# A change to a kernel

A Trainium2 kernel in raw Bass. Each change is traced through the code before it is run; then its result is given, and at the end why.

## The inputs

From the reference program:

~~~python
D_MODEL = 1024
BATCH = 1
SEQ = 512
DEPTH = 1
EPS = 1e-6
CONV_WIDTH = D_MODEL
CONV_K = 3
GDN_HEADS = 8
GDN_DK = 128
GDN_DV = 128
GDN_CONV_K = 4
GDN_CHUNK = 64
GDN_QK = GDN_HEADS * GDN_DK
GDN_VW = GDN_HEADS * GDN_DV
D_FF = 256 * ((8 * D_MODEL // 3 + 255) // 256)
FFN_CONV_K = 3
IN_SPLITS = (CONV_WIDTH, CONV_WIDTH, CONV_WIDTH, GDN_QK, GDN_QK, GDN_VW, GDN_VW, GDN_HEADS, GDN_HEADS, D_MODEL, D_MODEL)
IN_WIDTH = sum(IN_SPLITS)
CHUNK = 64
HEAD_DIM = 64
POOL_WINDOWS = (2, 4, 8, 16)
POOL_WIDTH = D_MODEL // 4
POOL_GROUP = POOL_WIDTH // len(POOL_WINDOWS)
DSA_WIDTH = 3 * D_MODEL // 8
DSA_HEADS = DSA_WIDTH // HEAD_DIM
FOX_WIDTH = 3 * D_MODEL // 8
FOX_HEADS = FOX_WIDTH // HEAD_DIM
MIX_WIDTH = POOL_WIDTH + DSA_WIDTH + FOX_WIDTH
IDX_HEADS = 8
IDX_DIM = 32
DSA_TOPK_MAX = 256
DSA_QBLOCK = 32
FOX_QBLOCK = 128
RMS_EPS = 1e-6
IN_COLS = 2 * POOL_WIDTH + 4 * DSA_WIDTH + IDX_HEADS * IDX_DIM + IDX_DIM + IDX_HEADS + 4 * FOX_WIDTH + FOX_HEADS
def setup_inputs(seed=0):
    out = dict(first_inputs(seed))
    for name, value in second_inputs(seed + 1).items():
        if name != "x":
            out[name + "_2"] = value
    return out
def setup_inputs(seed=0):
    import zlib
    import numpy as np
    out = dict(_drawn_inputs(seed))
    spreads = {}
    factors = {'gdn_norm_g': 7.622, 'norm_ffn_g': 3.721, 'norm_g_2': 5.373, 'final_g_2': 2.808}
    for name, (base, spread) in spreads.items():
        noise = np.random.default_rng([zlib.crc32(name.encode()), seed]).standard_normal(out[name].shape)
        drawn = base * np.exp(spread * noise) if base else spread * noise
        out[name] = __import__('jax').numpy.asarray(drawn.astype(out[name].dtype))
    for name, factor in factors.items():
        out[name] = (out[name] * factor).astype(out[name].dtype)
    return out
~~~

## The kernel

This version passes the check below. Parts that the changes do not touch are left out, as marked.

~~~python
from contextlib import ExitStack
import concourse.bass as bass
from concourse import mybir
P = 128
F32 = mybir.dt.float32
F32R = mybir.dt.float32r
ALU = mybir.AluOpType
ACT = mybir.ActivationFunctionType
AX_X = mybir.AxisListType.X
ds = bass.ds
T = 512
TC = T // P
D = 1024
KD = D // P
HEADS = 8
FF = 2816
FB = FF // P
EPS = 1e-6
NEG = -1.0e30
A_BG, A_CG, A_XV, A_Q, A_K, A_V, A_Z = (i * D for i in range(7))
A_AB = 7 * D
A_GA = A_AB + 2 * HEADS
A_GB = A_GA + D
H_HI, H_LO = 0, KD
YA_HI, YA_LO = 2 * KD, 3 * KD
YB_HI, YB_LO = 4 * KD, 5 * KD
MIX_HI, MIX_LO = 2 * KD, 3 * KD
FF_CUT = (12, 10)
FF_HI, FF_LO = 2 * KD, 4 * KD
SLOTS_A = 4 * KD
C_G, C_NEGE, C_E, C_BETA, C_BKD, C_EL = (TC * i for i in range(6))
N_COL = 6 * TC
N_TAP = 3 * 4 + 3
R_MIX_G = 0
R_CONV_A = 8
R_CONV_G = 32
R_FFN_G = 128
R_CONV_F = 136
R_FIN_G = R_CONV_F + 3 * 2 * FB
R_G2 = R_FIN_G + 8
R_PSC = R_G2 + 8
R_GDN_G = R_PSC + 2
R_END = R_GDN_G + 1
PAR_DMAS = 13
HX = 6
GROUPS = HX
IDX_HEADS = 8
TOPK = 128
FILL, TAKEN = -3.0e38, -3.3e38
B_PV, B_PG, B_DQ, B_DK, B_DV, B_DG, B_IQ = 0, 256, 512, 896, 1280, 1664, 2048
B_IK, B_IW, B_FQ, B_FK, B_FV, B_FG, B_FF = 2304, 2336, 2344, 2728, 3112, 3496, 3880
B_END = B_FF + HX
SEL_AT = [P * c * (c + 1) // 2 for c in range(TC + 1)]
Z_UNITS = ([("thin", 0, 0), ("iq", 0, B_IQ), ("iq", 1, B_IQ + P)]
# ... lines 55 to 58 left out
W_ORDER = (5, 6, 7, 2, 3, 4, 0, 1)
MASKED = -3.0e38
def readers():
    n = {"act": 0, "dve": 0}
    out = []
    for what, _, _ in Z_UNITS:
        who = "dve" if what == "k" else "act"
        n[who] += 1
        out.append((who, n[who]))
    return out
Z_READER = readers()
def reads_of(what):
    return [count for (name, _, _), (_, count) in zip(Z_UNITS, Z_READER) if name == what]
Q_READ, V_READ, G_READ, PV_READ, PG_READ = (reads_of(w) for w in ("q", "v", "g", "pv", "pg"))
# ... lines 73 to 102 left out
        for _, e in sorted(todo[slot], key=lambda x: x[0]):
# ... lines 104 to 107 left out
    def __init__(self, eng, sem):
        self.eng, self.sem, self.base, self.n = eng, sem, 0, 0
    def link(self, ins):
        ins.then_inc(self.sem, 1)
        self.n += 1
        self.eng.wait_ge(self.sem, self.base + self.n)
    def enter(self, i, per):
        self.at, self.base, self.n, self.per = self.base + self.n, self.base + self.n + i * per, 0, per
    def leave(self, turns):
        assert self.n == self.per, (self.n, self.per)
        self.base, self.n = self.at + turns * self.per, 0
def hybrid_block_kernel(nc, x, norm_mix_g, w_in, conv_a_w, gdn_conv_w, gdn_A_log, gdn_dt_bias, gdn_norm_g,
                        w_a_out, w_b_out, w_o, norm_ffn_g, w_up, ffn_conv_w, w_down, norm_final_g,
                        w_in_2, norm_g_2, pool_w_2, pool_scale_2, fox_bf_2, w_out_2, final_g_2, out):
    with ExitStack() as ctx:
        def sb(name, shape, dt=F32):
            return ctx.enter_context(nc.sbuf_tensor(name, shape, dt))
        def sem(name):
            return ctx.enter_context(nc.semaphore(name))
# ... lines 127 to 130 left out
        xT = sb("xT", [P, KD, T])
# ... lines 132 to 135 left out
        cx = sb("cx", [P, T])
        ca = sb("ca", [P, T])
        zs = sb("zs", [P, T])
        Kt = sb("Kt", [P, TC, P])
        Vt = sb("Vt", [P, TC, P])
        KT = sb("KT", [P, TC, P])
        QT = sb("QT", [P, TC, P])
        dec = sb("dec", [P, TC, P])
        LT = sb("LT", [P, TC, P])
        AT = sb("AT", [P, TC, P])
# ... lines 146 to 148 left out
        S = sb("S", [P, P])
# ... lines 150 to 153 left out
        ones = sb("ones", [P, P])
# ... lines 155 to 159 left out
        par = sb("par", [P, R_END])
# ... lines 161 to 174 left out
        guard = nc.sbuf_tensor("act_b", [P, 2 * KD, T], F32R)
# ... lines 176 to 186 left out
        def slot(n):
            return act_a[:, n, :] if n < SLOTS_A else act_b[:, n - SLOTS_A, :]
        def flat(t):
            return t[:].rearrange("p c j -> p (c j)")
        def ring(g, what):
            return gate[:, 4 * (g % 2) + what, :]
# ... lines 193 to 202 left out
        gb = ctx.enter_context(nc.psum_tensor("gb", [P, 4, T], F32))
        gd = ctx.enter_context(nc.psum_tensor("gd", [P, 4, T], F32))
        xin = gate[:].rearrange("p (c a) t -> p c (a t)", c=TC)
        prow = Kt[:].rearrange("p c j -> p (c j)")
        def wide(ap):
            return ap.unsqueeze(2).to_broadcast([P, TC, P])
        def over(ap):
            return ap.unsqueeze(1).to_broadcast([P, TC, P])
        def halved(ap, l, right=0):
            w = 2 << l
            v = ap.rearrange("p (b j) -> p b j", j=2 * w)
            return v[:, :, right * w:right * w + w]
        def bank(t):
            return t.rearrange("p (c j) -> p c j", c=TC)
        raw_landed = [sem(f"raw_landed{i}") for i in range(4)]
# ... lines 218 to 220 left out
        out_read = sem("out_read")
# ... lines 222 to 232 left out
        xsq_ready = sem("xsq_ready")
        xsq_used = sem("xsq_used")
        xss_ready = sem("xss_ready")
        xr_ready = sem("xr_ready")
        xrb_ready = sem("xrb_ready")
        xrb_kept = sem("xrb_kept")
        hn_ready = sem("hn_ready")
# ... lines 240 to 304 left out
        mix_lo = sem("mix_lo")
# ... lines 306 to 350 left out
        def blocks(w):
            return w[0].rearrange("(k p) n -> p k n", p=P)
        w_in_v, w_a_v, w_b_v, w_o_v = blocks(w_in), blocks(w_a_out), blocks(w_b_out), blocks(w_o)
        w_up_v, w_dn_v = blocks(w_up), blocks(w_down)
        N_AB = 0
        N_B = 1
        N_C1 = N_B + 8 * HEADS
        N_C2 = N_C1 + KD
        N_D = N_C2 + 2 * KD
        N_UP = [N_D + KD, 0]
        N_DN = [N_UP[0] + 2 * FF_CUT[0], 0]
        N_UP[1] = N_DN[0] + 2 * KD
        N_DN[1] = N_UP[1] + 2 * FF_CUT[1]
        N_Z = N_DN[1] + 2 * KD
        N_W = N_Z + len(Z_UNITS)
        POOL_SPLITS = range(N_Z + 9, N_Z + 20)
        plan = schedule()
        R_C2 = KD
        R_D = R_C2 + KD
        R_UP = [R_D + KD, R_D + KD + FF_CUT[0] + KD]
        R_DN = [R_UP[0] + FF_CUT[0], R_UP[1] + FF_CUT[1]]
        B_COLS = (A_Q, A_K, A_V, A_CG, A_XV, A_BG, A_GA, A_Z)
# ... lines 373 to 375 left out
            def load(n, i, src, k=KD):
                if not isinstance(n, int) or n >= 4:
                    sp.wait_ge(split_ready, n - 3)
                dst = raw[:, i % 4, 0:k * P].rearrange("p (k n) -> p k n", k=k)
                sp.dma_start(dst, src).then_inc(raw_landed[i % 4], 16)
# ... lines 381 to 403 left out
            def column(less):
                return ds(sp.snap(past) + less, P)
            def head_loads(h):
                for s in range(8):
                    load(N_B + 8 * h + s, N_B + s, w_in_v[:, :, column(B_COLS[s] - 3 * P)])
                sp.reg_add(past, past, P)
# ... lines 410 to 464 left out
        def _(pe):
            def unit(n, i, b, k0, rhs_hi, rhs_lo, kn=KD, first=True, last=True, parts=1, ready=None, high=None):
                pe.wait_ge(split_ready, n + 1)
                todo = []
                for k in range(kn):
                    hi = whi[:, i % 2, k * P:k * P + P]
                    lo = wlo[:, i % 2, k * P:k * P + P]
                    a, c = slot(rhs_hi + k0 + k), slot(rhs_lo + k0 + k)
                    todo += [(hi, a), (lo, a), (hi, c)]
                each = len(todo) // parts
                for m, (l, r) in enumerate(todo):
                    if high and m % 3 == 0:
                        pe.wait_ge(high[0], high[1] + m // 3 + 1)
                    if ready and m % 3 == (2 if high else 0):
                        pe.wait_ge(ready[0], ready[1] + m // 3 + 1)
                    ins = pe.matmul(gb[:, b, :], l, r, start=(first and m == 0), stop=(last and m == len(todo) - 1))
                    if m == len(todo) - 1:
                        ins.then_inc(unit_done, 1)
                    if (m + 1) % each == 0:
                        yield
            def whole(*a, **k):
                for _ in unit(*a, **k):
                    pass
            def norm_sum(n, ring, start, stop, bank=0):
                pe.wait_ge(xsq_ready, n + 1)
                pe.matmul(gd[:, bank, :], ones[:], (cx, ca)[ring][:], start=start, stop=stop).then_inc(xsq_used, 1)
            def norm_spread(norm, banks=(1,)):
                pe.wait_ge(xr_ready, norm + 1)
                for i, b in enumerate(banks):
                    for c in range(TC):
                        ins = pe.matmul(gd[:, b, c * P:c * P + P], rr[:, 4 + i, c:c + 1].to_broadcast([P, P]), ident[:],
                                        start=True, stop=True)
                ins.then_inc(xrb_ready, 1)
            pe.wait_ge(masks_ready, 1)
            for k in range(KD):
# ... lines 500 to 506 left out
                if k == 1:
                    pe.wait_ge(masks_ready, 2)
                if k:
                    norm_sum(k - 1, (k - 1) % 2, k == 1, False)
            pe.wait_ge(par_landed, 16 * PAR_DMAS)
            for r in range((R_END + P - 1) // P):
                m = min(P, R_END - r * P)
                ins = pe.transpose(gd[:, 1, r * P:r * P + m], prow[0:m, r * P:r * P + P], ident[0:m, 0:m])
            ins.then_inc(par_turned, 1)
            norm_sum(KD - 1, 1, False, True)
            pe.wait_ge(par_ready, 1)
            norm_spread(0)
            whole(N_AB, N_AB, 3, 0, H_HI, H_LO, ready=(h_ready, 0), high=(hn_hi, 0))
# ... lines 520 to 653 left out
            for j in range(KD):
                if j < 4:
                    pe.wait_ge((cg_ready, ya_ready, ga_ready, z_ready)[j], HEADS)
                else:
                    pe.wait_ge(out_read, j - 3)
                u = unit(N_C1 + j, N_C1 + j, j % 4, 0, YA_HI, YA_LO, parts=4)
                for m in range(4):
# ... lines 661 to 667 left out
            with pe.Fori(0, KD // 2) as i:
                for q in range(2):
                    pe.wait_ge(out_read, 2 * i + (R_C2 + q - 1))
                    whole(N_C2 + 4 * i + 2 * q, N_C2 + 2 * q, 2 * q, 0, H_HI, H_LO)
                    pe.wait_ge(yb_lo, HEADS)
                    whole(N_C2 + 4 * i + 2 * q + 1, N_C2 + 2 * q + 1, 2 * q + 1, 0, YB_HI, YB_LO)
            for j in range(KD):
                pe.wait_ge(out_read, R_D + (j - 3 if j >= 4 else -1 if j < 2 else 0))
                u = unit(N_D + j, N_D + j, j % 4, 0, MIX_HI, MIX_LO, parts=2, ready=(mix_lo, 0) if j == 0 else None)
                next(u)
                if j:
                    norm_sum(KD + j - 1, (j - 1) % 2, j == 1, False)
                for _ in u:
                    pass
            norm_sum(2 * KD - 1, 1, False, True)
            norm_spread(1)
            def down(f, i, sums=False):
                kh = FF_CUT[f] // 2
                for q in range(2):
                    pe.wait_ge(out_read, 2 * i + (R_DN[f] + q - 1))
                    for s in range(2):
                        if s == 0:
                            pe.wait_ge(up_lo, f * FF_CUT[0] + kh)
                        whole(N_DN[f] + 4 * i + 2 * q + s, N_DN[f] + 2 * q + s, q,
                              s * kh, FF_HI, FF_LO, kn=kh, first=(s == 0), last=(s == 1),
                              ready=(up_lo, f * FF_CUT[0] + kh) if q == 0 and s == 1 else None)
                        if sums and s == 0 and not (isinstance(i, int) and i == 0 and q == 0):
                            stream_sums(2 * i + q - 1)
            def stream_sums(j):
                peeled = isinstance(j, int)
                for i, b in ((0, 0), (1, 2)):
                    norm_sum(2 * j + (2 * KD + i), i, peeled and j == 0, peeled and j == KD - 1, b)
            for f in range(2):
                with pe.Fori(0, FF_CUT[f] // 2) as i:
                    for q in range(2):
                        pe.wait_ge(out_read, 2 * i + (R_UP[f] + q - 1))
                        for s in range(2):
                            if s:
                                pe.wait_ge(out_read, R_UP[f])
                            whole(N_UP[f] + 4 * i + 2 * q + s, N_UP[f] + 2 * q + s, 2 * q + s, 0, H_HI, H_LO,
                                  ready=(h_ready, KD) if f == q == s == 0 else None,
                                  high=(hn_hi, KD) if f == q == s == 0 else None)
                if f == 0:
                    with pe.Fori(0, KD // 2) as i:
                        down(f, i)
                else:
                    down(f, 0, sums=True)
                    with pe.Fori(1, KD // 2) as i:
                        down(f, i, sums=True)
            stream_sums(KD - 1)
            norm_spread(2, (1, 3))
            def beside(e):
                what = e[0]
# ... lines 721 to 725 left out
                elif what == "cum_f":
                    pe.wait_ge(f_ready, 1)
                    pe.matmul(gd[:, 3, 0:HX * TC], triu[:], sm[:, 0, 0:HX * TC], start=True, stop=False)
                    pe.matmul(gd[:, 3, 0:HX * TC], ones[:], sm[:, 1, 0:HX * TC], start=False, stop=True).then_inc(f_cum, 1)
                elif what == "turn_f":
                    pe.wait_ge(f_tok, 1)
# ... lines 732 to 734 left out
                elif what == "score":
# ... lines 736 to 739 left out
                    pe.matmul(gd[:, n % 2, 0:(c + 1) * P], iq[h // 4][:, c * P:c * P + P], ikz[h % 4][:, 0:(c + 1) * P],
                              start=True, stop=True).then_inc(score_done, 1)
                elif what == "turn_v":
                    g = e[1]
# ... lines 744 to 810 left out
            def place(c, half):
                b = 2 * c + half
                return gb[:, b, :] if b < 4 else gd[:, b - 4, :]
# ... lines 814 to 839 left out
        def _(sc):
            own = Steps(sc, act_order)
            def split(n, i, k=KD):
                sc.wait_ge(raw_landed[i % 4], (n + 4 - i % 4) * 4)
                if not isinstance(n, int) or n >= 2:
                    sc.wait_ge(unit_done, n - 1)
                sc.activation(whi[:, i % 2, 0:k * P], raw[:, i % 4, 0:k * P], ACT.Copy).then_inc(hi_ready, 1)
            def norm_square(n, ring, src, gain=1.0):
                if not isinstance(n, int) or n >= 2:
                    sc.wait_ge(xsq_used, n - 1)
                sc.activation((cx, ca)[ring][:], src, ACT.Square, scale=gain).then_inc(xsq_ready, 1)
            def norm_split(norm):
                for k in range(KD):
                    sc.wait_ge(hn_ready, KD * norm + k + 1)
                    sc.activation(act_a[:, H_HI + k, :], (qc, kc, vc)[k % 3][:], ACT.Copy).then_inc(hn_hi, 1)
            for k in range(KD):
                sc.wait_ge(x_turned, k + 1)
                sc.activation(xT[:, k, :], gd[:, 2 + k % 2, :], ACT.Copy).then_inc(xT_ready, 1)
                sc.wait_ge(xT_ready, k + 1)
                norm_square(k, k % 2, xT[:, k, :])
            split(N_AB, N_AB)
            split(N_B, N_B)
            norm_split(0)
            sc.wait_ge(unit_done, 1)
            sc.activation(Yb[:].rearrange("p c j -> p (c j)"), gb[:, 3, :], ACT.Copy).then_inc(ab_ready, 1)
            sc.wait_ge(abt_ready, 1)
            sc.activation(sm[:, 3, 0:32], sm[:, 2, 0:32], ACT.Exp, scale=-1.0)
            sc.activation(sm[:, 3, 32:64], sm[:, 2, 32:64], ACT.Exp, scale=-1.0)
            sc.activation(sm[:, 4, 0:HEADS], rows8[:, 0:HEADS], ACT.Exp).then_inc(ab_exp, 1)
            split(N_B + 1, N_B + 1)
            def decay_exps():
                sc.wait_ge(gcum_sb, 1)
                sc.activation(sm[:, 8, 0:32], sm[:, 5, 0:32], ACT.Exp)
                sc.activation(sm[:, 9, 0:32], sm[:, 6, 0:32], ACT.Exp)
                sc.activation(sm[:, 10, 0:32], sm[:, 7, 0:32], ACT.Exp).then_inc(cols_exp, 1)
            def step(g, h):
                if g == 0:
                    for i, dst in ((0, Ti), (1, Ui)):
                        sc.wait_ge(kq_turned, 2 * h + 1 + i)
                        sc.activation(dst[:], bank(gd[:, i, :]), ACT.Square).then_inc(sq_ready, 1)
                elif g == 2:
                    sc.wait_ge(arg_ready, h + 1)
                    sc.activation(dec[:], dec[:], ACT.Exp).then_inc(dec_ready, 1)
                elif g == 3:
                    for i, dst in ((0, KT), (1, QT)):
                        sc.wait_ge(back_done, 2 * h + 1 + i)
                        sc.activation(dst[:], bank(gd[:, i, :]), ACT.Copy,
                                      scale=(1.0, float(P) ** -0.5)[i]).then_inc(kt_ready, 1)
                elif g == 33:
                    sc.wait_ge(v_turned, h + 1)
                    if not (isinstance(h, int) and h == 0):
                        sc.wait_ge(yb_lo, h)
                    sc.activation(Vt[:], bank(gd[:, 1, :]), ACT.Copy).then_inc(vtok_ready, 1)
                elif g == 6:
                    sc.wait_ge(u_turned, h + 1)
# ... lines 895 to 932 left out
            def second_half(h, s):
                if s < 3:
                    sc.wait_ge(conv_done, 3 * h + s + 1)
                    dst = (qc, kc, vc)[s]
                    sc.activation(dst[:], dst[:], ACT.Silu).then_inc(conv_silu, 1)
                elif s == 5:
                    sc.wait_ge(ya_ready, h + 1)
                    sc.activation(act_a[:, ds(h + YA_HI, 1), :].rearrange("p a t -> p (a t)"), ca[:],
                                  ACT.Copy).then_inc(ya_hi, 1)
# ... lines 942 to 978 left out
            with sc.Fori(0, KD // 2) as i:
                for q in range(2):
                    sc.wait_ge(unit_done, N_C2 + 4 * i + 2 * q + 1)
                    sc.activation((qc, kc)[q][:], gb[:, 2 * q, :], ACT.Tanh, scale=0.5).then_inc(gb_tanh, 1)
                    split(N_C2 + 4 * i + 2 * q + 2, N_C2 + 2 * q + 2)
                    sc.wait_ge(mix_ready, 2 * i + q + 1)
                    sc.activation(act_a[:, ds(2 * i + (MIX_HI + q), 1), :].rearrange("p a t -> p (a t)"), (qc, kc)[q][:],
                                  ACT.Copy, scale=0.5).then_inc(mix_hi, 1)
                    split(N_C2 + 4 * i + 2 * q + 3, N_C2 + 2 * q + 3)
            for j in range(KD):
                if j < KD - 1:
                    split(N_D + j + 2, N_D + j + 2)
                sc.wait_ge(out_read, R_D + j + 1)
                norm_square(KD + j, j % 2, xT[:, j, :])
            split(N_D + KD + 1, N_D + KD + 1)
            norm_split(1)
            for f in range(2):
                with sc.Fori(0, FF_CUT[f] // 2) as i:
                    for q in range(2):
                        for s in range(2):
# ... lines 999 to 1005 left out
                            if s == 0:
                                sc.wait_ge(up_conv, j + 1)
                                sc.activation(dst[:], dst[:], ACT.Silu).then_inc(up_silu, 1)
                            else:
                                sc.wait_ge(up_ready, j + 1)
                                sc.activation(act_a[:, ds(2 * i + (FF_HI + q), 1), :].rearrange("p a t -> p (a t)"),
                                              (qc, vc)[q][:], ACT.Copy).then_inc(up_hi, 1)
                with sc.Fori(0, KD // 2) as i:
                    for s in range(4):
                        split(N_DN[f] + 4 * i + s + 2, N_DN[f] + s + 2)
                        if f and s % 2:
                            q = s // 2
                            sc.wait_ge(out_read, 2 * i + (R_DN[1] + q + 1))
                            xj = xT[:, ds(2 * i + q, 1), :].rearrange("p a t -> p (a t)")
                            norm_square(4 * i + (2 * KD + 2 * q), 0, xj)
                            norm_square(4 * i + (2 * KD + 2 * q + 1), 1, xj, par[:, ds(2 * i + (R_FIN_G + q), 1)])
            sc.wait_ge(xrb_ready, 3)
            sc.activation(flat(Vt), gd[:, 1, :], ACT.Copy).then_inc(xrb_kept, 1)
            norm_split(2)
            sc.wait_ge(pads_ready, 1)
            def z_out(u):
# ... lines 1027 to 1029 left out
                if what == "thin":
                    for i in range(4):
                        sc.activation(ikz[i][32 * i:32 * i + 32, :], src[0:32, :], ACT.Copy)
                    sc.activation(flat(iwff), src, ACT.Copy).then_inc(z_read, 1)
                elif what == "iq":
                    sc.activation(iq[g], src, ACT.Copy).then_inc(z_read, 1)
# ... lines 1036 to 1042 left out
                elif what == "q":
                    sc.wait_ge(s_done, TC * 2 * (g - 1))
                    sc.activation(ring(g, 0), src, ACT.Copy, scale=0.125).then_inc(z_read, 1)
                elif what == "v":
                    if g:
# ... lines 1048 to 1063 left out
            def mixed(i, k):
                sc.wait_ge(ot_ready, i + 1)
                sc.activation(act_a[:, MIX_HI + k, :], ot[:], ACT.Copy).then_inc(m_hi, 1)
            def beside(e):
                what = e[0]
                if what == "turn_iw":
                    sc.wait_ge(iw_split, 1)
                    sc.activation(sm[:, 3, 0:HX * TC], sm[:, 2, 0:HX * TC], ACT.Exp, scale=-1.0).then_inc(f_exp, 1)
                elif what == "turn_f":
                    sc.wait_ge(f_turned, 1)
                    sc.activation(frow[:, 0, :], gd[0:HX, 2, :], ACT.Copy)
                    sc.activation(frow[:, 1, :], gd[0:HX, 2, :], ACT.Copy, scale=-1.0).then_inc(f_rows, 1)
                elif what == "score":
                    _, n, c, h = e
                    if n >= 2:
                        sc.wait_ge(relu_used, n - 1)
                    sc.wait_ge(score_done, n + 1)
                    sc.activation(relu[n % 2][:, 0:(c + 1) * P], gd[:, n % 2, 0:(c + 1) * P], ACT.Relu).then_inc(relu_ready, 1)
                elif what == "turn_v":
                    g = e[1]
                    sc.wait_ge(v_turn_done, g + 1)
                    if g == 1:
                        sc.wait_ge(xT_norm, KD)
                    if g >= 2:
                        sc.wait_ge(pv_done, 2 * (g - 1))
                    sc.activation(flat(vt[g % 2]), gd[:, 2, :], ACT.Copy).then_inc(v_ready, 1)
                elif what == "s":
                    _, c, t = e
                    n = TC * t + c
                    sc.wait_ge(max_ready, n + 1)
                    if n >= TC:
                        sc.wait_ge(p_turned, n - TC + 1)
                    elif n == 2:
                        sc.wait_ge(relu_used, (TC - 1) * IDX_HEADS)
                    w = (c + 1) * P
                    sc.activation(prob[c][:, 0:w], gd[:, c % 2, 0:w], ACT.Exp, bias=small[:, 8 + c:9 + c], scale=-1.0,
                                  accum_out=small[:, 12 + c:13 + c]).then_inc(exp_ready, 1)
                elif what == "t":
                    _, c, t = e
                    n = TC * t + c
                    sc.wait_ge(p_turned, n + 1)
                    if t and c == 0:
                        sc.wait_ge(pv_done, t)
                    sc.activation(pT[:, 0:c + 1, c * P:c * P + P],
                                  gd[:, 2, 0:(c + 1) * P].rearrange("p (j q) -> p j q", q=P), ACT.Copy).then_inc(pT_ready, 1)
                elif what == "pv":
                    t = e[2]
                    if t % 2:
                        mixed(t // 2, (5, 6, 7, 2, 3, 4)[t // 2])
# ... lines 1113 to 1136 left out
        def _(dve):
            own = Steps(dve, dve_order)
            link = own.link
            def split(n, i, k=KD):
                if isinstance(n, int) and n in POOL_SPLITS:
                    return
                dve.wait_ge(hi_ready, n + 1)
                if isinstance(n, int) and n - 1 in POOL_SPLITS:
                    dve.wait_ge(split_ready, n)
                dve.tensor_tensor(wlo[:, i % 2, 0:k * P], raw[:, i % 4, 0:k * P],
                                  whi[:, i % 2, 0:k * P].bitcast(F32), ALU.subtract).then_inc(split_ready, 1)
            def log1p(e, s, t, out_):
                link(dve.tensor_scalar(s, e, 2.0, None, ALU.add))
                link(dve.reciprocal(s, s))
                link(dve.tensor_tensor(s, s, e, ALU.mult))
                link(dve.tensor_tensor(t, s, s, ALU.mult))
                link(dve.tensor_scalar(out_, t, 1.0 / 17, None, ALU.mult))
                for c in range(15, 1, -2):
                    link(dve.scalar_tensor_tensor(out_, out_, 1.0 / c, t, ALU.add, ALU.mult))
                link(dve.scalar_tensor_tensor(out_, out_, 1.0, s, ALU.add, ALU.mult))
                link(dve.tensor_scalar(out_, out_, 2.0, None, ALU.mult))
            def sum_positions(b=0, tmp=Yb):
                link(dve.tensor_tensor(tmp[:], bank(gd[:, b, :]), over(ident[:]), ALU.mult))
                link(dve.tensor_reduce(ss[:, b // 2, :], tmp[:], AX_X, ALU.add))
            def mean_square():
                return dve.tensor_scalar(rr[:, 0, :], ss[:, 0, :], 1.0 / D, EPS, ALU.mult, ALU.add)
            def normalise(norm, g0, b=1):
                dve.wait_ge(xrb_ready, norm + 1)
                def low_part(k):
                    dve.wait_ge(hn_hi, KD * norm + k + 1)
                    dve.tensor_tensor(act_a[:, H_LO + k, :], (qc, kc, vc)[k % 3][:], act_a[:, H_HI + k, :].bitcast(F32),
                                      ALU.subtract).then_inc(h_ready, 1)
                for k in range(KD):
                    if k >= 3:
                        dve.wait_ge(h_ready, KD * norm + k - 2)
                    dve.scalar_tensor_tensor((qc, kc, vc)[k % 3][:], xT[:, k, :], par[:, g0 + k:g0 + k + 1], gd[:, b, :],
                                             ALU.mult, ALU.mult).then_inc(hn_ready, 1)
                    if k:
                        low_part(k - 1)
                low_part(KD - 1)
            dve.memset(prow[:, :], 0.0).then_inc(prow_clear, 1)
            dve.wait_ge(par_turned, 1)
            dve.tensor_copy(par[:], gd[:, 1, 0:R_END]).then_inc(par_ready, 1)
            dve.wait_ge(par_ready, 1)
            link(dve.tensor_tensor(par[:, R_G2:R_G2 + KD], par[:, R_G2:R_G2 + KD], par[:, R_FIN_G:R_FIN_G + KD], ALU.mult))
# ... lines 1182 to 1186 left out
            link(dve.tensor_copy(htaps[:, :, 12:15],
                                 par[:, R_CONV_A:R_CONV_A + 24].rearrange("p (k h) -> p h k", k=3)))
            dve.wait_ge(xsq_used, KD)
            sum_positions()
            mean_square().then_inc(xss_ready, 1)
            split(N_AB, N_AB)
            split(N_B, N_B)
            normalise(0, R_MIX_G)
            dve.wait_ge(ab_turned, 1)
            abt = bank(gd[:, 0, :])
            hct = lambda ap: ap.rearrange("p (h c) -> p h c", c=TC)
            link(dve.tensor_tensor(hct(sm[:, 1, 0:32]), abt[:, :, 0:HEADS].rearrange("p c h -> p h c"),
                                   rows8[:, HEADS:2 * HEADS].unsqueeze(2).to_broadcast([P, HEADS, TC]), ALU.add))
            link(dve.tensor_copy(hct(sm[:, 2, 32:64]), abt[:, :, HEADS:2 * HEADS].rearrange("p c h -> p h c")))
            link(dve.tensor_scalar(sm[:, 2, 0:32], sm[:, 1, 0:32], -1.0, None, ALU.mult))
            dve.tensor_tensor(sm[:, 2, 0:32], sm[:, 2, 0:32], sm[:, 1, 0:32], ALU.max).then_inc(abt_ready, 1)
            split(N_B + 1, N_B + 1)
            dve.wait_ge(ab_exp, 1)
            link(dve.tensor_scalar(sm[:, 3, 32:64], sm[:, 3, 32:64], 1.0, None, ALU.add))
            link(dve.reciprocal(sm[:, 11, 0:32], sm[:, 3, 32:64]))
# ... lines 1207 to 1295 left out
            def head_columns(h):
                if not (isinstance(h, int) and h == 0):
                    dve.wait_ge(o_ready, 4 * h)
                dve.tensor_copy(hc[:], hcols[:, ds(h, 1), :].rearrange("p a n -> p (a n)")).then_inc(hc_ready, 1)
            def filter_a(h):
                for a in range(1, 3):
                    link(dve.scalar_tensor_tensor(ca[:, a:T], cx[:, 0:T - a], hw[:, 14 - a:15 - a], ca[:, a:T],
                                                  ALU.mult, ALU.add))
# ... lines 1304 to 1356 left out
            for j in range(KD):
# ... lines 1358 to 1365 left out
                dve.scalar_tensor_tensor(gate[:, j, :], gate[:, j, :], 1.0, gb[:, j % 4, :],
                                         ALU.add, ALU.mult).then_inc(out_read, 1)
            dve.wait_ge(out_read, KD)
            split(N_C2 + 1, N_C2 + 1)
            with dve.Fori(0, KD // 2) as i:
                for q in range(2):
# ... lines 1372 to 1374 left out
                    dve.wait_ge(gb_tanh, 2 * i + q + 1)
                    dve.scalar_tensor_tensor(m[:], m[:], 1.0, gb[:, 2 * q + 1, :], ALU.add, ALU.mult).then_inc(out_read, 1)
                    dve.wait_ge(out_read, 2 * i + (R_C2 + q + 1))
                    dve.tensor_tensor(m[:], m[:], gate[:, ds(2 * i + q, 1), :].rearrange("p a t -> p (a t)"),
                                      ALU.add).then_inc(mix_ready, 1)
                    dve.wait_ge(mix_hi, 2 * i + q + 1)
                    dve.scalar_tensor_tensor(act_a[:, ds(2 * i + (MIX_LO + q), 1), :].rearrange("p a t -> p (a t)"), m[:], 0.5,
                                             act_a[:, ds(2 * i + (MIX_HI + q), 1), :].rearrange("p a t -> p (a t)").bitcast(F32),
                                             ALU.mult, ALU.subtract).then_inc(mix_lo, 1)
                    split(N_C2 + 4 * i + 2 * q + 3, N_C2 + 2 * q + 3)
            for j in range(KD):
                dve.wait_ge(unit_done, N_D + j + 1)
                dve.tensor_tensor(xT[:, j, :], xT[:, j, :], gb[:, j % 4, :], ALU.add).then_inc(out_read, 1)
                split(N_D + j + 2, N_D + j + 2)
            dve.wait_ge(xsq_used, 2 * KD)
            sum_positions()
            mean_square().then_inc(xss_ready, 1)
            normalise(1, R_FFN_G)
            for f in range(2):
                with dve.Fori(0, FF_CUT[f] // 2) as i:
                    own.enter(i, 4)
                    for q in range(2):
                        for s in range(2):
# ... lines 1398 to 1400 left out
                            for a in range(1, 3):
# ... lines 1402 to 1405 left out
                                if a == 1:
                                    link(ins)
                            ins.then_inc((up_conv, out_read)[s], 1)
                            split(N_UP[f] + 4 * i + 2 * q + s + 2, N_UP[f] + 2 * q + s + 2)
                            if s == 1:
                                g = (qc, vc)[q]
                                dve.wait_ge(up_silu, j + 1)
                                dve.wait_ge(out_read, 2 * i + (R_UP[f] + q + 1))
                                dve.tensor_tensor(g[:], g[:], dst[:], ALU.mult).then_inc(up_ready, 1)
                                dve.wait_ge(up_hi, j + 1)
                                dve.tensor_tensor(act_b[:, ds(2 * i + (FF_LO - SLOTS_A + q), 1), :].rearrange("p a t -> p (a t)"), g[:],
# ... lines 1417 to 1419 left out
                with dve.Fori(0, KD // 2) as i:
                    for q in range(2):
                        split(N_DN[f] + 4 * i + 2 * q + 2, N_DN[f] + 2 * q + 2)
                        dve.wait_ge(unit_done, N_DN[f] + 4 * i + 2 * q + 2)
                        xj = xT[:, ds(2 * i + q, 1), :].rearrange("p a t -> p (a t)")
                        dve.tensor_tensor(xj, xj, gb[:, q, :], ALU.add).then_inc(out_read, 1)
                        split(N_DN[f] + 4 * i + 2 * q + 3, N_DN[f] + 2 * q + 3)
            dve.wait_ge(xsq_used, 4 * KD)
            sum_positions(0, Yb)
            link(mean_square())
            sum_positions(2, Kt)
# ... lines 1431 to 1514 left out
            def low(i, k):
                dve.wait_ge(m_hi, i + 1)
                dve.tensor_tensor(act_a[:, MIX_LO + k, :], ot[:], act_a[:, MIX_HI + k, :].bitcast(F32),
                                  ALU.subtract).then_inc(m_lo, 1)
# ... lines 1519 to 1551 left out
            def pool_out(b):
                dve.wait_ge(pool_done, b + 1)
                dve.wait_ge(z_read, PG_READ[b])
                dve.wait_ge(m_lo, GROUPS + b)
                dve.scalar_tensor_tensor(ot[:], gb[:, (len(Z_UNITS) - 4 + b) % 4, :], par[:, R_PSC + b:R_PSC + b + 1], sg[b][:],
                                         ALU.mult, ALU.mult).then_inc(ot_ready, 1)
                low(GROUPS + b, b)
# ... lines 1559 to 1579 left out
        def _(pool):
            own = Steps(pool, pool_order)
            link = own.link
            def keep(out_, in_, pattern, base, mult, op=ALU.is_ge, fill=0.0):
                link(pool.affine_select(out=out_, in_=in_, pattern=pattern, compare_op=op, fill=fill,
                                        base=base, channel_multiplier=mult))
# ... lines 1586 to 1606 left out
            def model_norm(norm):
                pool.wait_ge(xss_ready, norm + 1)
                pool.tensor_tensor(rr[:, 4, :], rr[:, 0, :], mhalf[:, 0:TC], ALU.pow).then_inc(xr_ready, 1)
            model_norm(0)
            def rsqrt_sum(dst, src, tmp, guard):
                link(pool.tensor_tensor(tmp, src, guard[:], ALU.add))
                return pool.tensor_tensor(dst, tmp, mhalf[:, 0:TC], ALU.pow)
            def head_a(h):
                pool.wait_ge(ss_ready, 2 * h + 1)
                rsqrt_sum(rr[:, 2, :], ss[:, 0, :], rr[:, 0, :], eps_one).then_inc(r_ready, 1)
                pool.wait_ge(ss_ready, 2 * h + 2)
                rsqrt_sum(rr[:, 3, :], ss[:, 1, :], rr[:, 1, :], eps_one).then_inc(r_ready, 1)
                pool.wait_ge(hc_ready, h + 1)
                pool.wait_ge(dec_ready, h + 1)
                pool.tensor_tensor(LT[:], dec[:], wide(hc[:, C_BETA:C_BETA + TC]), ALU.mult).then_inc(decb_ready, 1)
            def head_b(h):
                pool.wait_ge(oss_ready, h + 1)
                rsqrt_sum(rr[:, 5, :], ss[:, 2, :], rr[:, 6, :], eps_head).then_inc(or_ready, 1)
# ... lines 1625 to 1628 left out
                head_a(h)
            own.leave(HEADS - 1)
            head_b(HEADS - 1)
            model_norm(1)
            pool.wait_ge(out_read, R_D)
            for i in range(4):
                ins = pool.memset(ikz[i], 0.0)
# ... lines 1636 to 1648 left out
                    for t in range(16):
                        ins = pool.memset(small[rows, 48 + 16 * g + t:49 + 16 * g + t], 1.0 / min(t + 1, window))
                    link(ins)
            pool.wait_ge(xss_ready, 3)
            pool.tensor_tensor(rr[:, 4:6, :], rr[:, 0:2, :], mhalf[:].rearrange("p (a c) -> p a c", a=2),
                               ALU.pow).then_inc(xr_ready, 1)
            pool.memset(pw[:], 0.0).then_inc(late_clear, 1)
# ... lines 1656 to 1660 left out
            def decay_rows(g):
                for i in range(2):
                    r = 64 - 64 * i
                    h = 2 * g + i
                    pool.dma_start(ring(g, i)[r + 32:r + 33, :], frow[h:h + 1, 0, :]).then_inc(f_put[g], 16)
                    pool.dma_start(ring(g, 2 + i)[r:r + 1, :], frow[h:h + 1, 1, :]).then_inc(f_put[g], 16)
            decay_rows(0)
            decay_rows(1)
            pool.wait_ge(xrb_kept, 1)
            for k in range(KD):
                pool.wait_ge(hn_ready, 2 * KD + k + 1)
                link(pool.tensor_scalar(xT[:, k, :], xT[:, k, :], par[:, R_FIN_G + k:R_FIN_G + k + 1], None, ALU.mult))
                pool.tensor_tensor(xT[:, k, :], xT[:, k, :], flat(Vt), ALU.mult).then_inc(xT_norm, 1)
            pool.wait_ge(split_ready, POOL_SPLITS[0])
            for n in POOL_SPLITS:
# ... lines 1676 to 1685 left out
_INS = ["x", "norm_mix_g", "w_in", "conv_a_w", "gdn_conv_w", "gdn_A_log", "gdn_dt_bias", "gdn_norm_g", "w_a_out",
        "w_b_out", "w_o", "norm_ffn_g", "w_up", "ffn_conv_w", "w_down", "norm_final_g", "w_in_2", "norm_g_2",
        "pool_w_2", "pool_scale_2", "fox_bf_2", "w_out_2", "final_g_2"]
def kernel(**inputs):
# ... lines 1690 to 1695 left out
    for name in _INS:
        a = _np.ascontiguousarray(inputs[name])
        arrays[f"in_{name}_dram"] = a
        args.append(nc.dram_tensor(f"in_{name}_dram", a.shape, _mybir.dt.from_np(a.dtype), kind="ExternalInput").ap())
    args.append(nc.dram_tensor("out_0_dram", (1, T, D), F32, kind="ExternalOutput").ap())
# ... lines 1701 to 1704 left out
~~~

## The check

Each version is built for the chip and then run in the instruction-level simulator with its race detector on. The run must end, and the outputs must be finite and agree with the reference within bounds. A version can fail by a data race, a semaphore race, a deadlock, NaN or inf, wrong values, a read of memory that it has not written, or a refusal by the build. The simulator fills memory that was never written with NaN and refuses most reads of bytes that still belong to an earlier tile.

## Change 1, to the kernel above

~~~diff
--- before.py
+++ after.py
@@ -233,6 +233,7 @@
         xsq_ready = sem("xsq_ready")
         xsq_used = sem("xsq_used")
         xss_ready = sem("xss_ready")
+        sq_added = sem("sq_added")
         xr_ready = sem("xr_ready")
         xrb_ready = sem("xrb_ready")
         xrb_kept = sem("xrb_kept")
@@ -485,9 +486,8 @@
             def whole(*a, **k):
                 for _ in unit(*a, **k):
                     pass
-            def norm_sum(n, ring, start, stop, bank=0):
-                pe.wait_ge(xsq_ready, n + 1)
-                pe.matmul(gd[:, bank, :], ones[:], (cx, ca)[ring][:], start=start, stop=stop).then_inc(xsq_used, 1)
+            def norm_sum(squares, start, stop, b=0):
+                return pe.matmul(gd[:, b, :], ones[:], squares, start=start, stop=stop)
             def norm_spread(norm, banks=(1,)):
                 pe.wait_ge(xr_ready, norm + 1)
                 for i, b in enumerate(banks):
@@ -507,13 +507,15 @@
                 if k == 1:
                     pe.wait_ge(masks_ready, 2)
                 if k:
-                    norm_sum(k - 1, (k - 1) % 2, k == 1, False)
+                    pe.wait_ge(xsq_ready, k)
+                    norm_sum((cx, ca)[(k - 1) % 2][:], k == 1, False).then_inc(xsq_used, 1)
             pe.wait_ge(par_landed, 16 * PAR_DMAS)
             for r in range((R_END + P - 1) // P):
                 m = min(P, R_END - r * P)
                 ins = pe.transpose(gd[:, 1, r * P:r * P + m], prow[0:m, r * P:r * P + P], ident[0:m, 0:m])
             ins.then_inc(par_turned, 1)
-            norm_sum(KD - 1, 1, False, True)
+            pe.wait_ge(xsq_ready, KD)
+            norm_sum(ca[:], False, True).then_inc(xsq_used, 1)
             pe.wait_ge(par_ready, 1)
             norm_spread(0)
             whole(N_AB, N_AB, 3, 0, H_HI, H_LO, ready=(h_ready, 0), high=(hn_hi, 0))
@@ -673,15 +675,13 @@
                     whole(N_C2 + 4 * i + 2 * q + 1, N_C2 + 2 * q + 1, 2 * q + 1, 0, YB_HI, YB_LO)
             for j in range(KD):
                 pe.wait_ge(out_read, R_D + (j - 3 if j >= 4 else -1 if j < 2 else 0))
-                u = unit(N_D + j, N_D + j, j % 4, 0, MIX_HI, MIX_LO, parts=2, ready=(mix_lo, 0) if j == 0 else None)
-                next(u)
-                if j:
-                    norm_sum(KD + j - 1, (j - 1) % 2, j == 1, False)
-                for _ in u:
-                    pass
-            norm_sum(2 * KD - 1, 1, False, True)
+                whole(N_D + j, N_D + j, j % 4, 0, MIX_HI, MIX_LO, ready=(mix_lo, 0) if j == 0 else None)
+            pe.wait_ge(sq_added, KD - 2)
+            norm_sum(zs[:], True, False)
+            pe.wait_ge(xsq_ready, 2 * KD)
+            norm_sum(ca[:], False, True).then_inc(xsq_used, 1)
             norm_spread(1)
-            def down(f, i, sums=False):
+            def down(f, i):
                 kh = FF_CUT[f] // 2
                 for q in range(2):
                     pe.wait_ge(out_read, 2 * i + (R_DN[f] + q - 1))
@@ -691,12 +691,6 @@
                         whole(N_DN[f] + 4 * i + 2 * q + s, N_DN[f] + 2 * q + s, q,
                               s * kh, FF_HI, FF_LO, kn=kh, first=(s == 0), last=(s == 1),
                               ready=(up_lo, f * FF_CUT[0] + kh) if q == 0 and s == 1 else None)
-                        if sums and s == 0 and not (isinstance(i, int) and i == 0 and q == 0):
-                            stream_sums(2 * i + q - 1)
-            def stream_sums(j):
-                peeled = isinstance(j, int)
-                for i, b in ((0, 0), (1, 2)):
-                    norm_sum(2 * j + (2 * KD + i), i, peeled and j == 0, peeled and j == KD - 1, b)
             for f in range(2):
                 with pe.Fori(0, FF_CUT[f] // 2) as i:
                     for q in range(2):
@@ -707,14 +701,15 @@
                             whole(N_UP[f] + 4 * i + 2 * q + s, N_UP[f] + 2 * q + s, 2 * q + s, 0, H_HI, H_LO,
                                   ready=(h_ready, KD) if f == q == s == 0 else None,
                                   high=(hn_hi, KD) if f == q == s == 0 else None)
-                if f == 0:
-                    with pe.Fori(0, KD // 2) as i:
-                        down(f, i)
-                else:
-                    down(f, 0, sums=True)
-                    with pe.Fori(1, KD // 2) as i:
-                        down(f, i, sums=True)
-            stream_sums(KD - 1)
+                with pe.Fori(0, KD // 2) as i:
+                    down(f, i)
+            pe.wait_ge(sq_added, 3 * (KD - 2))
+            norm_sum(zs[:], True, False)
+            norm_sum(flat(Kt), True, False, 2)
+            pe.wait_ge(xsq_ready, 4 * KD - 1)
+            norm_sum(ca[:], False, True)
+            pe.wait_ge(xsq_ready, 4 * KD)
+            norm_sum(flat(QT), False, True, 2).then_inc(xsq_used, 1)
             norm_spread(2, (1, 3))
             def beside(e):
                 what = e[0]
@@ -844,10 +839,8 @@
                 if not isinstance(n, int) or n >= 2:
                     sc.wait_ge(unit_done, n - 1)
                 sc.activation(whi[:, i % 2, 0:k * P], raw[:, i % 4, 0:k * P], ACT.Copy).then_inc(hi_ready, 1)
-            def norm_square(n, ring, src, gain=1.0):
-                if not isinstance(n, int) or n >= 2:
-                    sc.wait_ge(xsq_used, n - 1)
-                sc.activation((cx, ca)[ring][:], src, ACT.Square, scale=gain).then_inc(xsq_ready, 1)
+            def norm_square(dst, src, gain=1.0):
+                sc.activation(dst, src, ACT.Square, scale=gain).then_inc(xsq_ready, 1)
             def norm_split(norm):
                 for k in range(KD):
                     sc.wait_ge(hn_ready, KD * norm + k + 1)
@@ -856,17 +849,19 @@
                 sc.wait_ge(x_turned, k + 1)
                 sc.activation(xT[:, k, :], gd[:, 2 + k % 2, :], ACT.Copy).then_inc(xT_ready, 1)
                 sc.wait_ge(xT_ready, k + 1)
-                norm_square(k, k % 2, xT[:, k, :])
+                if k >= 2:
+                    sc.wait_ge(xsq_used, k - 1)
+                norm_square((cx, ca)[k % 2][:], xT[:, k, :])
             split(N_AB, N_AB)
             split(N_B, N_B)
             norm_split(0)
             sc.wait_ge(unit_done, 1)
             sc.activation(Yb[:].rearrange("p c j -> p (c j)"), gb[:, 3, :], ACT.Copy).then_inc(ab_ready, 1)
+            split(N_B + 1, N_B + 1)
             sc.wait_ge(abt_ready, 1)
             sc.activation(sm[:, 3, 0:32], sm[:, 2, 0:32], ACT.Exp, scale=-1.0)
             sc.activation(sm[:, 3, 32:64], sm[:, 2, 32:64], ACT.Exp, scale=-1.0)
             sc.activation(sm[:, 4, 0:HEADS], rows8[:, 0:HEADS], ACT.Exp).then_inc(ab_exp, 1)
-            split(N_B + 1, N_B + 1)
             def decay_exps():
                 sc.wait_ge(gcum_sb, 1)
                 sc.activation(sm[:, 8, 0:32], sm[:, 5, 0:32], ACT.Exp)
@@ -989,7 +984,9 @@
                 if j < KD - 1:
                     split(N_D + j + 2, N_D + j + 2)
                 sc.wait_ge(out_read, R_D + j + 1)
-                norm_square(KD + j, j % 2, xT[:, j, :])
+                if j >= 3:
+                    sc.wait_ge(sq_added, j - 2)
+                norm_square((cx, ca)[j % 2][:] if j else zs[:], xT[:, j, :])
             split(N_D + KD + 1, N_D + KD + 1)
             norm_split(1)
             for f in range(2):
@@ -1010,15 +1007,23 @@
                                 sc.wait_ge(up_ready, j + 1)
                                 sc.activation(act_a[:, ds(2 * i + (FF_HI + q), 1), :].rearrange("p a t -> p (a t)"),
                                               (qc, vc)[q][:], ACT.Copy).then_inc(up_hi, 1)
-                with sc.Fori(0, KD // 2) as i:
-                    for s in range(4):
-                        split(N_DN[f] + 4 * i + s + 2, N_DN[f] + s + 2)
-                        if f and s % 2:
-                            q = s // 2
-                            sc.wait_ge(out_read, 2 * i + (R_DN[1] + q + 1))
-                            xj = xT[:, ds(2 * i + q, 1), :].rearrange("p a t -> p (a t)")
-                            norm_square(4 * i + (2 * KD + 2 * q), 0, xj)
-                            norm_square(4 * i + (2 * KD + 2 * q + 1), 1, xj, par[:, ds(2 * i + (R_FIN_G + q), 1)])
+                if f == 0:
+                    with sc.Fori(0, KD // 2) as i:
+                        for s in range(4):
+                            split(N_DN[f] + 4 * i + s + 2, N_DN[f] + s + 2)
+                else:
+                    for j in range(KD):
+                        if j < KD - 1:
+                            for s in range(2):
+                                split(N_DN[1] + 2 * j + s + 2, N_DN[1] + 2 * j + s + 2)
+                        sc.wait_ge(out_read, R_DN[1] + j + 1)
+                        if j >= 3:
+                            sc.wait_ge(sq_added, KD - 2 + 2 * (j - 2))
+                        norm_square((cx, ca)[j % 2][:] if j else zs[:], xT[:, j, :])
+                        norm_square(flat((KT, QT)[j % 2]) if j else flat(Kt), xT[:, j, :],
+                                    par[:, R_FIN_G + j:R_FIN_G + j + 1])
+                    for s in range(2):
+                        split(N_DN[1] + 2 * KD + s, N_DN[1] + 2 * KD + s)
             sc.wait_ge(xrb_ready, 3)
             sc.activation(flat(Vt), gd[:, 1, :], ACT.Copy).then_inc(xrb_kept, 1)
             norm_split(2)
@@ -1192,6 +1197,7 @@
             split(N_AB, N_AB)
             split(N_B, N_B)
             normalise(0, R_MIX_G)
+            split(N_B + 1, N_B + 1)
             dve.wait_ge(ab_turned, 1)
             abt = bank(gd[:, 0, :])
             hct = lambda ap: ap.rearrange("p (h c) -> p h c", c=TC)
@@ -1200,7 +1206,6 @@
             link(dve.tensor_copy(hct(sm[:, 2, 32:64]), abt[:, :, HEADS:2 * HEADS].rearrange("p c h -> p h c")))
             link(dve.tensor_scalar(sm[:, 2, 0:32], sm[:, 1, 0:32], -1.0, None, ALU.mult))
             dve.tensor_tensor(sm[:, 2, 0:32], sm[:, 2, 0:32], sm[:, 1, 0:32], ALU.max).then_inc(abt_ready, 1)
-            split(N_B + 1, N_B + 1)
             dve.wait_ge(ab_exp, 1)
             link(dve.tensor_scalar(sm[:, 3, 32:64], sm[:, 3, 32:64], 1.0, None, ALU.add))
             link(dve.reciprocal(sm[:, 11, 0:32], sm[:, 3, 32:64]))
@@ -1386,7 +1391,7 @@
                 dve.wait_ge(unit_done, N_D + j + 1)
                 dve.tensor_tensor(xT[:, j, :], xT[:, j, :], gb[:, j % 4, :], ALU.add).then_inc(out_read, 1)
                 split(N_D + j + 2, N_D + j + 2)
-            dve.wait_ge(xsq_used, 2 * KD)
+            dve.wait_ge(xsq_used, KD + 1)
             sum_positions()
             mean_square().then_inc(xss_ready, 1)
             normalise(1, R_FFN_G)
@@ -1424,7 +1429,7 @@
                         xj = xT[:, ds(2 * i + q, 1), :].rearrange("p a t -> p (a t)")
                         dve.tensor_tensor(xj, xj, gb[:, q, :], ALU.add).then_inc(out_read, 1)
                         split(N_DN[f] + 4 * i + 2 * q + 3, N_DN[f] + 2 * q + 3)
-            dve.wait_ge(xsq_used, 4 * KD)
+            dve.wait_ge(xsq_used, KD + 2)
             sum_positions(0, Yb)
             link(mean_square())
             sum_positions(2, Kt)
@@ -1629,6 +1634,11 @@
                 head_a(h)
             own.leave(HEADS - 1)
             head_b(HEADS - 1)
+            for j in range(1, KD - 1):
+                pool.wait_ge(xsq_ready, KD + j + 1)
+                if j >= 2:
+                    pool.wait_ge(sq_added, j - 1)
+                pool.tensor_tensor(zs[:], zs[:], (cx, ca)[j % 2][:], ALU.add).then_inc(sq_added, 1)
             model_norm(1)
             pool.wait_ge(out_read, R_D)
             for i in range(4):
@@ -1649,6 +1659,12 @@
                     for t in range(16):
                         ins = pool.memset(small[rows, 48 + 16 * g + t:49 + 16 * g + t], 1.0 / min(t + 1, window))
                     link(ins)
+            for j in range(1, KD - 1):
+                for i, (acc, squares) in enumerate(((zs[:], (cx, ca)[j % 2][:]), (flat(Kt), flat((KT, QT)[j % 2])))):
+                    pool.wait_ge(xsq_ready, 2 * (KD + j) + i + 1)
+                    if j >= 2:
+                        pool.wait_ge(sq_added, KD - 2 + 2 * (j - 2) + i + 1)
+                    pool.tensor_tensor(acc, acc, squares, ALU.add).then_inc(sq_added, 1)
             pool.wait_ge(xss_ready, 3)
             pool.tensor_tensor(rr[:, 4:6, :], rr[:, 0:2, :], mhalf[:].rearrange("p (a c) -> p a c", a=2),
                                ALU.pow).then_inc(xr_ready, 1)
~~~

### Trace

1. The hunks in order:
   - A new semaphore `sq_added`.
   - PE `norm_sum` becomes a bare matmul into `gd` bank `b`.
   - The norm 0 calls carry their own `xsq_ready` waits.
   - The norm 1 and norm 2 sums shrink to two matmuls per bank (`zs`/`ca` in bank 0, `Kt`/`QT` in bank 2). `stream_sums` and the peeled `down` go.
   - ACT `norm_square` takes a destination and loses its `xsq_used` wait.
   - ACT and DVE both move `split(N_B + 1)` earlier.
   - ACT norm 1 squares go to `zs`, then `ca`/`cx`.
   - ACT's f=1 down loop is unrolled, with squares into `zs`, `Kt`, `cx`/`ca`, `KT`/`QT` and the last two splits after the loop.
   - DVE `xsq_used` thresholds become KD+1 and KD+2.
   - Pool gains two add loops on `zs` and `Kt`.

2. Norm 0. `pe.wait_ge(xsq_ready, k)` before square k-1 is the old `n + 1`. The last sum waits 8 and reads `ca`, and 7 % 2 = 1. ACT's `if k >= 2: sc.wait_ge(xsq_used, k - 1)` equals the old guard. `xsq_used` ends at 8. The same schedule as before.

3. The moved `split(N_B + 1)`, n = 2. Does ACT now need something DVE gives later? ACT waits for the third load and for `unit_done` 1, which it has already met for the `Yb` copy. DVE's split waits `hi_ready` 3, and ACT issues that without `abt_ready`. `ab_ready` comes before it on ACT, so the path to `ab_turned` stays open. The `wlo` slot 0 rewritten was read by unit 0, finished by `unit_done` 1. That question closes on `sc.wait_ge(unit_done, n - 1)`.

4. Norm 1, by numbers. ACT j=0 writes `zs` (`xsq_ready` 9), j=1 `ca` (10), j=2 `cx` (11), j=3 `ca` after `sq_added` 1, j=7 `ca` after `sq_added` 5 (16). Pool at j=1 waits 10 and adds `ca`; at j=2 it waits 11 and its own `sq_added` 1 and adds `cx`; at j=6 it waits 15 and `sq_added` 5, reaching 6. Is a ring slot overwritten while still read? j=3 reuses the slot that add 1 read, and waits for that add to finish. j=7 reuses the slot of add 5, and waits for 5. Each reuse has its semaphore.

5. PE waits `sq_added` 6, starts bank 0 from `zs`, then waits `xsq_ready` 16 and stops with `ca`, taking `xsq_used` to 9 = KD + 1, DVE's new threshold. The zero region is bank 0 only, and the first matmul has start. The PSUM page says matmuls complete in program order, so the increment on the second covers the first. Does Pool block anyone here? It comes to these adds after `head_b(HEADS - 1)` and waits only on its own earlier adds and on ACT squares, which need DVE's `out_read`. DVE's loop adds first and calls `split(N_D + j + 2)` afterwards, so ACT's wait `out_read` R_D+j+1 does not depend on a split that ACT has yet to make. No cycle in norm 1.

6. Norm 2 counts. j=0 gives `zs` 17 and `Kt` 18; j=1 gives `ca` 19 and `QT` 20; j=2 gives `cx` 21 and `KT` 22; j=7 gives `ca` 31 and `QT` 32. Pool j=1 waits 19 and 20; j=2 waits 21 with `sq_added` 7, and 22 with 8; j=6 ends at 18 = 3 * (KD - 2). ACT at j=3 waits 8 (both adds of j=1), at j=7 waits 16 (both adds of j=5). PE waits 18, 31, 32 and brings `xsq_used` to 10 = KD + 2. These numbers agree.

7. Could the memset of `ikz` or other late buffers overlay `KT`, `QT` or `zs`? The lines that define those views are left out, so nothing is claimed about them.

8. The f=1 down loop on ACT. Old order per i: splits +2, +3, square of j=2i, splits +4, +5, square of j=2i+1. So j=7 had splits +16 and +17 before its wait on `out_read`. The new loop makes splits 2j+2 and 2j+3 only `if j < KD - 1`:
   - j=0: splits N_DN+2, +3, then wait `out_read` R_DN+1.
   - j=3: splits +8, +9, then wait R_DN+4.
   - j=6: splits +14, +15, then wait R_DN+7.
   - j=7: no split, straight to `sc.wait_ge(out_read, R_DN[1] + j + 1)`, i.e. R_DN+8. Splits +16 and +17 follow after the loop.

   The slot indices match: the absolute i has the same value modulo 4 and 2 as the old one, since each Fori turn adds 4.

9. Does DVE produce `out_read` R_DN+8 without split +16? Its body is unchanged: `split(N_DN[f] + 4 * i + 2 * q + 2, ...)`, then `dve.wait_ge(unit_done, ...)`, then `dve.tensor_tensor(xj, xj, gb[:, q, :], ALU.add).then_inc(out_read, 1)`, then split +3. The split comes before the add, unlike norm 1.
   - j=0: split +2 first; ACT made it before waiting. Add gives R_DN+1.
   - j=6 (i=3, q=0): split +14, made by ACT at its j=6. Add gives R_DN+7, then split +15.
   - j=7 (i=3, q=1): 12 + 2 + 2 = 16, so DVE calls split +16 before the add.

10. That split runs `dve.wait_ge(hi_ready, n + 1)` with n = N_DN[1]+16, so it needs N_DN[1]+17. Does the early return for `POOL_SPLITS` skip it? n carries a Fori variable and is not an int, and N_DN[1]+16 is N_Z, below N_Z + 9, so the wait is real.

11. `hi_ready` rises by one per ACT split, in order of n (n = 0 gives 1). After split +15 it stands at N_DN[1]+16. The next increment is the ACT split placed after the loop, behind ACT's wait for R_DN[1]+8. `out_read` then stands at R_DN[1]+7, and its next increment is the DVE add behind the `hi_ready` wait. ACT waits for DVE's add; DVE waits for ACT's split. Each engine's stream is in order, so neither can move past its wait.

12. Could a third engine supply either count? The printed increments of `hi_ready` at this point come from ACT's `split`, and those of `out_read` in this phase from DVE's add. PE finishes unit N_DN+15, then waits `xsq_ready` 31 for a square of j=7. Pool finishes its adds up to j=6 and waits `xss_ready` 3. Both stall behind the pair.

13. Weighing. The counters, ring reuse and PSUM groups checked hold; the aliasing of late buffers is unseen. The moved pair of splits behind j=7 closes a two-engine wait cycle on every schedule, late in the first block's second down projection, before the final norm. Expected: the run stops there with ACT at `out_read` and DVE at `hi_ready`, a deadlock.

Verdict before the run: it deadlocks (chance of passing: 3 in 100).

### Result

The version deadlocked.

~~~text
DeadlockException: Deadlock detected!
simulate(): machine quiescent with 44 timeline(s) still parked — deadlock:
  core 0 I-2595: parked on SemWait { wait: SyncWait { sync_type: semaphore, id: 122, ant_name: Some("xsq_ready"), wait_mode: sem_ge_imm, wait_value: Some(31), wait_reg: None }, receive_overhead_ns: 29 }
  core 0 I-5046: parked on SemWait { wait: SyncWait { sync_type: semaphore, id: 107, ant_name: Some("out_read"), wait_mode: sem_ge_imm, wait_value: Some(62), wait_reg: None }, receive_overhead_ns: 4 }
  core 0 I-509: parked on SemWait { wait: SyncWait { sync_type: semaphore, id: 105, ant_name: Some("split_ready"), wait_mode: sem_ge_imm, wait_value: Some(174), wait_reg: None }, receive_overhead_ns: 0 }
[cut]
~~~

## Trying a fix

Steps 8 to 11 found this. `out_read` 62 is `R_DN[1]` 54 plus 8, ACT's wait at j=7; `xsq_ready` 31 is PE's wait from step 12. `split_ready` 174 matches the load of n = 177, one above the 173 reached. DVE's `hi_ready` line is cut.

~~~diff
--- before.py
+++ after.py
@@ -1014,7 +1014,6 @@
                 else:
                     for j in range(KD):
-                        if j < KD - 1:
-                            for s in range(2):
-                                split(N_DN[1] + 2 * j + s + 2, N_DN[1] + 2 * j + s + 2)
+                        for s in range(2 if j < KD - 1 else 1):
+                            split(N_DN[1] + 2 * j + s + 2, N_DN[1] + 2 * j + s + 2)
                         sc.wait_ge(out_read, R_DN[1] + j + 1)
                         if j >= 3:
@@ -1023,6 +1022,5 @@
                         norm_square(flat((KT, QT)[j % 2]) if j else flat(Kt), xT[:, j, :],
                                     par[:, R_FIN_G + j:R_FIN_G + j + 1])
-                    for s in range(2):
-                        split(N_DN[1] + 2 * KD + s, N_DN[1] + 2 * KD + s)
+                    split(N_DN[1] + 2 * KD + 1, N_DN[1] + 2 * KD + 1)
             sc.wait_ge(xrb_ready, 3)
             sc.activation(flat(Vt), gd[:, 1, :], ACT.Copy).then_inc(xrb_kept, 1)
~~~

At j=7 ACT now makes split 173 before waiting for `out_read` 62, so `hi_ready` reaches 174 and DVE can add. Split 174 stays after the squares, and DVE asks for it only after that add. Each split is still made once, in order, and split 173 needs only `unit_done` 172, which no square holds back. The risk left is a hidden overlap of `zs`, `Kt`, `KT` or `QT` with late buffers defined in left-out lines. Chance of passing: 87 in 100.

The patched version passed the check.

The run confirms that the cycle is gone and that no race, NaN or wrong value hid behind it; the patched version was not run on a chip. The patch cures the fault and adds no wait. It gives up one of the two splits moved behind the last squares. The forecast's "needs only `unit_done` 172" is false: ACT's split 173 also waits for `raw_landed[1]`. Neither count needs a square of j=7; the squares of earlier turns do stand ahead of split 173 in ACT's stream, so "no square holds back" holds only for the last turn.

## Why change 1 failed

The deciding rule is in the code: each engine runs its stream in order, and DVE's half of a split waits through `hi_ready` for ACT's half. Before the change, ACT made both splits of a turn ahead of its wait for `out_read`, in the last turn too, so DVE's split ahead of the add always had its high half. A chip would hang too: the Trainium skill's page "Debugging Trainium Hangs" names unsatisfiable semaphore waits as a cause (not run).

The trace in hindsight. The forecast was right, and for the real cause. Steps 8 to 11 decided it, and they hold. Step 12's place for PE, `xsq_ready` 31, is confirmed by the message; its place for Pool at `xss_ready` 3 is not in the printed part. Step 7 left open whether late buffers overlay `KT`, `QT` or `zs`, since that rests on left-out lines; the patched version keeps the change's use of those buffers, and the check raised no fault there. The counts of steps 2 to 6 also stand in the patched version, which passed.

To carry over. When a loop whose turns exchange work between two engines is unrolled or its last turn trimmed, replay that last turn on both engines: whatever the partner does before the awaited increment must not need work that was moved behind the wait.
